# A change to a kernel

A Trainium2 kernel in raw Bass. Each change is traced through the code before it is run; then its result is given, and at the end why.

## The inputs

From the reference program:

~~~python
D_MODEL = 1024
BATCH = 1
SEQ = 1024
DEPTH = 1
DEC_BATCH = 8
DEC_SEQ = 8
PAST_LEN = 8192
PAGE_SIZE = 128
MIX_WIDTH = D_MODEL
C_CONV = MIX_WIDTH // 2
C_RWKV = MIX_WIDTH - C_CONV
HEAD_DIM = 64
N_HEADS = C_RWKV // HEAD_DIM
CONV_WIDTH = 31
D_DECAY_LORA = 64
D_AAA_LORA = 64
D_GATE_LORA = 128
D_SHIFT = 3 * C_RWKV + D_DECAY_LORA + D_AAA_LORA + D_GATE_LORA
D_IN = 2 * C_CONV + D_SHIFT
N_EXPERT_GROUPS = 4
EXPERTS_PER_GROUP = 8
TOP_K = 2
D_EXPERT = 256
RMS_EPS = 1e-6
LN_EPS = 1e-5
GN_EPS = 64e-5
RWKV_SPLITS = (C_RWKV, 2 * C_RWKV, 3 * C_RWKV, 3 * C_RWKV + D_DECAY_LORA,
               3 * C_RWKV + D_DECAY_LORA + D_AAA_LORA)
kernel_name = "hymba_conformer_rwkv7_hiermoe_step"
~~~

The reference program's inputs, by name, type and shape:

~~~text
x_prompt: float32 [1, 1024, 1024]
x_sample: float32 [8, 8, 1024]
state_conv: float32 [1, 8, 30, 512]
state_shift: float32 [1, 8, 1792]
state_wkv: float32 [1, 8, 8, 64, 64]
norm1_g: float32 [1, 1024]
w_in: float32 [1, 1024, 2816]
conv_w: float32 [1, 31, 512]
conv_b: float32 [1, 512]
conv_ln_g: float32 [1, 512]
conv_ln_b: float32 [1, 512]
mu_shift: float32 [1, 1792]
w0: float32 [1, 512]
w_decay_up: float32 [1, 64, 512]
a0: float32 [1, 512]
w_aaa_up: float32 [1, 64, 512]
w_gate_up: float32 [1, 128, 512]
k_k: float32 [1, 512]
k_a: float32 [1, 512]
r_k: float32 [1, 512]
gn_g: float32 [1, 512]
gn_b: float32 [1, 512]
w_out: float32 [1, 1024, 1024]
norm2_g: float32 [1, 1024]
w_router_group: float32 [1, 1024, 4]
b_router_group: float32 [1, 4]
w_router_expert: float32 [1, 1024, 32]
b_router_expert: float32 [1, 32]
w_exp_gate: float32 [1, 4, 8, 1024, 256]
w_exp_up: float32 [1, 4, 8, 1024, 256]
w_exp_down: float32 [1, 4, 8, 256, 1024]
norm_f_g: float32 [1024]
~~~

## The kernel

This version passes the check below. Parts that the changes do not touch are left out, as marked.

~~~python
from contextlib import ExitStack
import numpy as np
import concourse.bass as bass
from concourse import mybir
F32 = mybir.dt.float32
U32 = mybir.dt.uint32
ALU = mybir.AluOpType
ACT = mybir.ActivationFunctionType
AX = mybir.AxisListType
P = 128
D = 1024
DC = D // P
# ... lines 13 to 15 left out
N = SEQ + NS
NT = SEQ // P + 1
C = 512
# ... lines 19 to 22 left out
DS = 1792
ZT = DS // P
MT = (2 * C + DS) // P
NG, EG = 4, 8
# ... lines 27 to 37 stand in the diff
HXW = HB + SEQ + SB * (HB + ST)
ZW = 1 + SEQ + SB * (1 + ST)
# ... lines 40 to 52 left out
def hybrid_decoder_step(nc, x_prompt, x_sample, state_conv, state_shift, state_wkv, norm1_g, w_in, conv_w, conv_b,
                        conv_ln_g, conv_ln_b, mu_shift, w0, w_decay_up, a0, w_aaa_up, w_gate_up, k_k, k_a, r_k,
                        gn_g, gn_b, w_out, norm2_g, w_router_group, b_router_group, w_router_expert,
                        b_router_expert, w_exp_gate, w_exp_up, w_exp_down, norm_f_g,
                        y_prompt, y_sample, new_conv_p, new_shift_p, new_wkv_p, new_conv_s, new_shift_s, new_wkv_s):
    ctx = ExitStack()
    with ctx:
        def sb(name, shape, dt=F32):
            return ctx.enter_context(nc.sbuf_tensor(name, shape, dt))
        def sem(name):
# ... lines 63 to 73 stand in the diff
        seqmask = late[:, 3 * C:].rearrange("p (b n) -> p b n", b=SB)
        rowmask = sb("rowmask", [P, SB])
        headsum = sb("headsum", [P, P])
        headmean = sb("headmean", [P, P])
        head_sel = sb("head_sel", [P, CT, 8])
        head_back = sb("head_back", [P, CT, P])
        chmean = sb("chmean", [P, P])
        before = sb("before", [P, P])
# ... lines 82 to 87 left out
        gain = sb("gain", [P, D])
# ... lines 89 to 91 left out
        arena = sb("arena", [P, ARENA])
        def at(off, *shape):
            n = int(np.prod(shape))
            assert off + n <= ARENA, (off, n)
            v = arena[:, off:off + n]
            if len(shape) > 1:
                names = "abcdef"[:len(shape)]
                v = v.rearrange(f"p ({' '.join(names)}) -> p {' '.join(names)}",
                                **{k: s for k, s in zip(names[1:], shape[1:])})
            return v
# ... lines 102 to 104 left out
        O_HX = O_R1
        O_WIN = O_HX + CT * HXW
        O_XR = O_WIN + 6 * DC * P
        O_CO = O_XR + 5 * D
        O_EX = O_CO + CT * N
# ... lines 110 to 141 left out
        off = [O_HX]
        def take(*shape):
            v = at(off[0], *shape)
            off[0] += int(np.prod(shape))
            return v
# ... lines 147 to 156 left out
        off[0] = O_XR
# ... lines 158 to 165 left out
        off[0] = O_WIN + NT * C
# ... lines 167 to 172 left out
        off[0] = O_XN + CT * SB * P
# ... lines 174 to 188 left out
        off[0] = O_ZS + NT * D
        xn2 = [take(D) for _ in range(2)]
        x2T = [take(DC, P) for _ in range(2)]
        squares2 = take(D)
        assert off[0] <= O_XN
        def pieces(ap3, ap2, hp):
            return ((ap3[:, 0:NT - 1, hp, :], ap2[:, 0:SEQ].rearrange("p (i n) -> p i n", n=P)),
                    (ap3[:, NT - 1, hp, 0:NS], ap2[:, SEQ:N]))
        w_rt = w_da[:, 0:DC * (NG + NE)].rearrange("p (c n) -> p c n", c=DC)
# ... lines 198 to 212 stand in the diff
        r_km = take(NT)
        r_e4, r_es, r_key8 = take(NT, NG, EG), take(NT, EG), take(NT, EG)
        r_m1, r_m2, r_ex, r_den = take(NT), take(NT), take(NT), take(NT)
        r_o = take(TOPK, NT, EG)
        O_OH = off[0]
        r_oh = take(TOPK, NT, NE)
        r_m = take(NT, NE)
# ... lines 220 to 267 stand in the diff
        fin_sq = [at(O_XN + (2 * YS + 2 + s) * D, D) for s in range(2)]
        def banks(b, n=1):
            return ps[:, b:b + n, :].rearrange("p b n -> p (b n)")
# ... lines 271 to 277 left out
        x_loaded = [sem(f"x_loaded{s}") for s in range(3)]
        sq_done, ms_done, std_done, xn_done = sem("sq_done"), sem("ms_done"), sem("std_done"), sem("xn_done")
        xT_psum, xT_act, xT_dve = sem("xT_psum"), sem("xT_act"), sem("xT_dve")
        w_loaded = [sem(f"w_loaded{s}") for s in range(6)]
# ... lines 282 to 326 left out
        gate_psum, mix_done = sem("gate_psum"), sem("mix_done")
        tables2_in = sem("tables2_in")
# ... lines 329 to 337 stand in the diff
        turns_ready = sem("turns_ready")
# ... lines 339 to 366 stand in the diff
        def _(sp):
            def load_x(i):
                if i >= 3:
                    sp.wait_ge(xn_done, i - 2)
                src = x_prompt[0, i * P:(i + 1) * P, :] if i < NT - 1 else x_sample.rearrange("b t d -> (b t) d")
                sp.dma_start(x_in[i % 3][0:rows_of(i), :], src).then_inc(x_loaded[i % 3], 16)
            load_x(0)
            sp.dma_start(gain[:, :], norm1_g[0, :].partition_broadcast(P)).then_inc(gain1_in, 16)
# ... lines 375 to 391 left out
            for q, t in enumerate(ORDER):
                if q >= 6:
                    sp.wait_ge(proj_done, q - 5)
                sp.dma_start(win[q % 6][:, :, :], w_in[0, :, t * P:(t + 1) * P].rearrange("(c p) n -> p c n", p=P))\
                    .then_inc(w_loaded[q % 6], 16)
# ... lines 397 to 420 left out
            sp.dma_start(gain[:, :], norm2_g[0, :].partition_broadcast(P)).then_inc(tables2_in, 16)
            sp.dma_start(w_rt[:, :, 0:NG], w_router_group[0].rearrange("(p c) n -> p c n", c=DC)).then_inc(tables2_in, 16)
            sp.dma_start(w_rt[:, :, NG:], w_router_expert[0].rearrange("(p c) n -> p c n", c=DC)).then_inc(tables2_in, 16)
# ... lines 424 to 428 left out
            for i in range(NT):
# ... lines 430 to 432 left out
                src = x_prompt[0, i * P:(i + 1) * P, :] if i < NT - 1 else x_sample.rearrange("b t d -> (b t) d")
                sp.dma_start(xres[i % 3][0:r, :], src).then_inc(x_loaded[i % 3], 16)
# ... lines 435 to 438 left out
                        .then_inc(xn2_stored[j % 2], 16)
            for j in range(NT - 2, NT):
# ... lines 441 to 464 stand in the diff
                sp.wait_ge(fin_done, i + 1)
                dst = y_prompt[0, i * P:(i + 1) * P, :] if i < NT - 1 else y_sample.rearrange("b t d -> (b t) d")
                sp.dma_start(dst, fin[i % 2][0:r, :]).then_inc(fin_out[i % 2], 16)
            for i in range(NT):
                r = rows_of(i)
                if i >= YS:
                    sp.wait_ge(ff_done, i - YS + 1)
                sp.dma_start(yk[i % YS][0:r, :, :], y_pairs[i * P:i * P + r, :, :]).then_inc(yk_in[i % YS], 16)
# ... lines 473 to 482 left out
        def _(pool):
            step = [0]
            def link(ins):
                step[0] += 1
                ins.then_inc(pool_chain, 1)
                pool.wait_ge(pool_chain, step[0])
# ... lines 489 to 493 left out
            pool.sem_inc(const_ready, 1)
# ... lines 495 to 565 left out
            def stage_in(i, r, first=False):
# ... lines 567 to 572 left out
                pool.tensor_copy(vst[:, :, 0:r], zs[:, V0:V0 + CT, bass.ds(i * P, r)]).then_inc(c_in, 1)
# ... lines 574 to 592 left out
            stage_in(0, P, first=True)
            scaled_r_k(0, 0, P, first=True)
            rwkv_turns(pool, pool_turn)
# ... lines 596 to 605 stand in the diff
            pool.wait_ge(xn2_stored[0], 16 * ((NT + 1) // 2))
            pool.wait_ge(xn2_stored[1], 16 * (NT // 2))
            pool.wait_ge(lg_done, NT)
            def clear(s):
                for v in s:
                    ins = pool.memset(xg[v], 0.0)
                ins.then_inc(xg_zero, 1)
            clear((0, 1))
# ... lines 614 to 653 stand in the diff
        @block.scalar
        def _(act):
            def square(i):
                r = rows_of(i)
                act.wait_ge(x_loaded[i % 3], 16 * (i // 3 + 1))
# ... lines 659 to 664 left out
            def copy_T(i):
                act.wait_ge(xT_psum, i + 1)
                r = rows_of(i)
                act.activation(xnT[:, 0:4, i * P:i * P + r],
                               banks(2 * (i % 2)).rearrange("p (c n) -> p c n", c=4)[:, :, 0:r], ACT.Copy)\
                    .then_inc(xT_act, 1)
# ... lines 671 to 679 left out
            for q, t in enumerate(ORDER):
                pr = banks(3 * (q % 2), 3)
                act.wait_ge(proj_done, q + 1)
                if q < NCONV:
                    if q % 2 == 0:
                        if q >= 2:
                            act.wait_ge(hx_ready, q // 2)
                        else:
                            act.wait_ge(xn_done, NT)
                            act.wait_ge(xT_psum, NT)
                        act.activation(sig[:, :], pr[:, 0:N], ACT.Sigmoid).then_inc(sig_done, 1)
# ... lines 691 to 701 left out
                act.activation(zb[:, 0:1], stat[:, 7, 0:1], ACT.Copy).then_inc(z_ready, 1)
            act.wait_ge(zs_done, ZT)
            act.activation(zs[0:64, WA0, :], zs[0:64, WA0, :], ACT.Tanh)
            act.activation(zs[:, GL0, :], zs[:, GL0, :], ACT.Sigmoid).then_inc(tanh_done, 1)
            for h in range(2):
                act.wait_ge(tail_psum, h + 1)
                act.activation(shift_tail[0:1 + SB, h * 7 * P:(h + 1) * 7 * P], banks(6, 2)[0:1 + SB, 0:7 * P],
                               ACT.Copy).then_inc(tail_copied, 1)
# ... lines 710 to 713 left out
            for i in range(NT):
                act.wait_ge(decay_sum, i + 1)
                r = rows_of(i)
                act.activation(sgw[0:r, i, :], sgw[0:r, i, :], ACT.Sigmoid).then_inc(decay_done, 1)
# ... lines 718 to 752 left out
            def tok_copies(i, r):
                for j, (dst, b) in enumerate(((vtok, 0), (btok, 1), (ktok, 0))):
                    act.wait_ge(tok_psum, 3 * i + j + 1)
                    src = banks(b).rearrange("p (h n) -> p h n", h=CT)
# ... lines 757 to 762 left out
            def xt_copy(m):
                act.wait_ge(m_psum, m + 1)
                src = banks(4)[0:64, :].rearrange("p (h n) -> p h n", h=CT)
# ... lines 766 to 799 left out
            act.activation(s_stage[0:64, :], banks(0)[0:64, :], ACT.Copy).then_inc(fin_copied, 1)
# ... lines 801 to 834 left out
            def copy_T2(i):
                r = rows_of(i)
                act.wait_ge(xT_psum, NT + i + 1)
                if i >= 2:
                    act.wait_ge(lg_psum, i - 1)
                act.activation(x2T[i % 2][:, 0:4, 0:r], banks(4).rearrange("p (c n) -> p c n", c=4)[:, :, 0:r],
                               ACT.Copy).then_inc(xT_act, 1)
# ... lines 842 to 846 left out
            act.wait_ge(softmax_in, 1)
# ... lines 848 to 878 stand in the diff
            copy_down(0)
# ... lines 880 to 886 stand in the diff
                    act.wait_ge(ff_done, i + 1)
# ... lines 888 to 894 left out
        def _(pe):
# ... lines 896 to 909 left out
            for i in range(NT):
                r = rows_of(i)
                pe.wait_ge(xn_done, i + 1)
                if i >= 2:
                    pe.wait_ge(xT_act, i - 1)
                    pe.wait_ge(xT_dve, i - 1)
# ... lines 916 to 918 left out
                ins.then_inc(xT_psum, 1)
                if i == 3:
                    tables()
            pe.wait_ge(xT_act, NT)
            pe.wait_ge(xT_dve, NT)
            pe.wait_ge(tables_done, 1)
            for q in range(MT):
                pe.wait_ge(w_loaded[q % 6], 16 * (q // 6 + 1))
# ... lines 927 to 942 left out
            def tail(step, dst, srcs):
                if step:
                    pe.wait_ge(tail_copied, step)
# ... lines 946 to 1258 left out
            def route(i):
                r = rows_of(i)
                pe.wait_ge(xn2_done, i + 1)
                if i:
                    pe.wait_ge(xT_act, NT + i)
                    pe.wait_ge(xT_dve, NT + i)
# ... lines 1265 to 1267 left out
                ins.then_inc(xT_psum, 1)
            def logits(i):
                r = rows_of(i)
                pe.wait_ge(xT_act, NT + i + 1)
                pe.wait_ge(xT_dve, NT + i + 1)
# ... lines 1273 to 1289 left out
            pe.matmul(rk[:, 0:(NT + 1) * NE], ones[:, :], r_cum.rearrange("p i e -> p (i e)"), start=True, stop=False,
                      skip_group_check=True)
            pe.matmul(rk[:, 0:NT * NE], before[:, :], r_m.rearrange("p i e -> p (i e)"), start=False, stop=True,
                      skip_group_check=True).then_inc(rank_psum, 1)
            for k in range(TOPK):
# ... lines 1295 to 1351 stand in the diff
        def _(dve):
            step = [0]
            def link(ins):
                step[0] += 1
                ins.then_inc(dve_chain, 1)
                dve.wait_ge(dve_chain, step[0])
# ... lines 1358 to 1364 left out
            def scale(i):
# ... lines 1366 to 1370 left out
                if i >= 2:
                    dve.wait_ge(xT_psum, i - 1)
# ... lines 1373 to 1375 left out
            def copy_T(i):
                dve.wait_ge(xT_psum, i + 1)
                r = rows_of(i)
                dve.tensor_copy(xnT[:, 4:8, i * P:i * P + r],
                                banks(2 * (i % 2) + 1).rearrange("p (c n) -> p c n", c=4)[:, :, 0:r])\
                    .then_inc(xT_dve, 1)
# ... lines 1382 to 1505 left out
            def tok_copy(i, j, dst, b):
                dve.wait_ge(tok_psum, 3 * i + j + 1)
                src = banks(b).rearrange("p (h n) -> p h n", h=CT)
# ... lines 1509 to 1516 left out
            def masked_k(n, c, mask):
                dve.wait_ge(gk_psum, n + 1)
                src = banks(4 + c).rearrange("p (h e n) -> p h e n", h=CT, e=2)
# ... lines 1520 to 1531 left out
            def xt_copy():
                src = banks(5)[0:64, :].rearrange("p (h n) -> p h n", h=CT)
# ... lines 1534 to 1729 left out
            def TT(out, a, b, op):
                link(dve.tensor_tensor(out, a, b, op))
            def TS(out, a, s1, s2, op0, op1=ALU.bypass):
                link(dve.tensor_scalar(out, a, s1, s2, op0, op1))
            def RED(out, a, op):
                link(dve.tensor_reduce(out, a, AX.X, op))
            def last_dim(v, n):
                return v.unsqueeze(len(v.shape)).broadcast_to([*v.shape, n])
            def first(out, values, top, n, key):
# ... lines 1739 to 1747 left out
            dve.tensor_tensor(r_gd, gl, last_dim(r_gmax, NG), ALU.subtract).then_inc(softmax_in, 1)
# ... lines 1749 to 1781 left out
            n_thr = N // HS - 1
# ... lines 1783 to 1785 left out
            RED(r_x, r_xc, ALU.add)
            TS(r_x, r_x, 1.0, None, ALU.add)
            TS(r_s[0][:, 1, :], r_x, 0.0, None, ALU.add)
            a, b = r_s
            for d in (1, 2, 4, 8, 16):
                fa = a.rearrange("p a n -> p (a n)")
                TT(b[:, 1, :], fa[:, NE:], fa[:, NE - d:2 * NE - d], ALU.add)
                a, b = b, a
# ... lines 1794 to 1884 stand in the diff
                                                   op1=ALU.add)
                    if k == 0:
                        link(ins)
                ins.then_inc(ff_done, 1)
            def last_mean_square(i):
                r = rows_of(i)
                dve.wait_ge(sq_done, 2 * NT + i + 1)
                dve.tensor_scalar(stat[0:r, 1, i:i + 1], stat[0:r, 0, i:i + 1], 1.0 / D, RMS_EPS, ALU.mult, ALU.add)\
                    .then_inc(ms_done, 1)
            def last_scale(i):
# ... lines 1895 to 1902 left out
                dve.scalar_tensor_tensor(out=fin[i % 2][0:r, :], in0=hres[0:r, i, :], scalar=stat[0:r, 3, i:i + 1],
                                         in1=gain_f[0:r, :], op0=ALU.mult, op1=ALU.mult).then_inc(fin_done, 1)
# ... lines 1905 to 1918 left out
def kernel(**inputs):
# ... lines 1920 to 1925 left out
    for name in _INS:
        a = _np.ascontiguousarray(inputs[name])
        arrays[f"in_{name}_dram"] = a
        args.append(nc.dram_tensor(f"in_{name}_dram", a.shape, _mybir.dt.from_np(a.dtype), kind="ExternalInput").ap())
    for i, (shape, dtype) in enumerate(_OUTS):
        dt = _mybir.dt.from_np(_np.dtype(dtype))
        args.append(nc.dram_tensor(f"out_{i}_dram", shape, dt, kind="ExternalOutput").ap())
# ... lines 1933 to 1935 left out
~~~

## The check

Each version is built for the chip and then run in the instruction-level simulator with its race detector on. The run must end, and the outputs must be finite and agree with the reference within bounds. A version can fail by a data race, a semaphore race, a deadlock, NaN or inf, wrong values, a read of memory that it has not written, or a refusal by the build. The simulator fills memory that was never written with NaN and refuses most reads of bytes that still belong to an earlier tile.

## Change 1, to the kernel above

~~~diff
--- before.py
+++ after.py
@@ -27,11 +27,11 @@
 NE = NG * EG
 F = 256
 TOPK = 2
-UN = 2
+UT = 4
 HS = P // 2
 RW = 4
 NUNIT = NE + (N * TOPK - NE) // HS
-NPAIR = -(-NUNIT // (2 * UN)) * UN
+NUP = -(-NUNIT // UT) * UT
 RMS_EPS, LN_EPS, GN_EPS = 1e-6, 1e-5, 64e-5
 LOGW = -float(np.exp(-0.5))
 BIG = 1.0e30
@@ -63,11 +63,12 @@
             return ctx.enter_context(nc.semaphore(name))
         xn2_rows = nc.dram_tensor("xn2_rows", (N, D), F32, kind="Internal").ap()
         y_rows = nc.dram_tensor("y_rows", (N * TOPK, D), F32, kind="Internal").ap()
+        y_halves = y_rows.rearrange("r (h d) -> (r h) d", h=2)
         ident = sb("ident", [P, P])
-        tri_cum = sb("tri_cum", [P, 2, 2, 64])
+        masks = sb("masks", [P, 512])
+        tri_cum = masks[:, 0:256].rearrange("p (a b n) -> p a b n", a=2, b=2)
+        mask_ar, mask_ar8 = (masks[:, k:k + 128].rearrange("p (a n) -> p a n", a=2) for k in (256, 384))
         tri_cum8 = sb("tri_cum8", [NS, 2, 64])
-        mask_ar = sb("mask_ar", [P, 2, 64])
-        mask_ar8 = sb("mask_ar8", [P, 2, 64])
         mask_lv = sb("mask_lv", [P, LV, 64])
         mask_lv0t = sb("mask_lv0t", [P, 64])
         late = sb("late", [P, 4 * C])
@@ -198,15 +199,15 @@
         b_rt = w0_all[:, 0:NG + NE]
         lg = at(O_EX, NT, NG + NE)
         O_RT = O_ZS + NT * D + 2 * D
-        NCOL = NPAIR
+        NCOL = NUP // 2
         off[0] = O_EX + 330
         r_desc = take(EG)
         r_thr = take(N // HS - 1)
-        r_pthr = take(NCOL - 1)
         r_rthr = take(NE // RW)
         r_iots = take(P)
-        r_iotc = take(2 * NCOL)
-        r_val = take(2, NT, TOPK)
+        r_iotc = take(NUP)
+        r_val = take(NT)
+        r_pid = take(1)
         assert off[0] <= O_EX + 640
         off[0] = O_CO
         r_gmax, r_pg, r_gd, r_key4, r_g1 = take(NT), take(NT), take(NT, NG), take(NT, NG), take(NT, NG)
@@ -220,48 +221,45 @@
         r_cum = take(NT + 1, NE)
         r_c = take(NT + 1, NE)
         r_tmp = take(TOPK, NT, NE)
-        r_eq = take(NT, NCOL)
         r_xc = take(NE, N // HS - 1)
         r_s = [take(2, NE) for _ in range(2)]
         r_x = take(NE)
         assert off[0] <= O_EX
-        r_tc = at(O_OH, 2 * NCOL, NE)
-        r_pc = at(O_OH, NE, NCOL - 1)
-        r_ac = at(O_OH, RW, NCOL, NE // RW)
-        r_ar = at(O_OH + RW * NCOL * (NE // RW), RW, NCOL)
+        r_tc = at(O_OH, NUP, NE)
         off[0] = O_CO
-        r_te = take(2 * NCOL)
-        r_fl = take(2 * NCOL)
-        r_fc = at(O_OH, 2 * NCOL, NE // RW)
+        r_te = take(NUP)
+        r_fl = take(NUP)
+        r_fc = at(O_OH, NUP, NE // RW)
         r_n = take(2)
-        assert off[0] <= O_OH and 2 * NCOL * NE <= 2 * TOPK * NT * NE + NT * NE + 2 * (NT + 1) * NE + NT * NCOL
-        r_rank, r_base, r_pair, r_slot = (at(O_RT + 32 * k, TOPK * NT) for k in range(4))
+        assert off[0] <= O_OH and NUP * NE <= 2 * TOPK * NT * NE + NT * NE + 2 * (NT + 1) * NE             + NE * (N // HS - 1)
+        r_rank, r_base, r_unit, r_slot = (at(O_RT + 32 * k, TOPK * NT) for k in range(4))
         off[0] = O_RT + 128
-        r_qc = take(TOPK * NT, NCOL - 1)
-        r_f = take(2, NCOL)
-        r_z = take(2, NCOL)
+        r_qc = take(TOPK * NT, N // HS - 1)
+        r_f = take(NUP)
+        r_k1 = take(NUP)
+        r_z = take(NUP)
+        r_g = take(NUP)
+        r_ph = take(1)
         r_os = [take(NT, P), at(O_EX + 640, NT, P)]
         assert off[0] <= O_XN
-        r_ot = [at(O_OH, NT, 2, NCOL), at(O_OH + NT * 2 * NCOL, NT, 2, NCOL)]
-        assert O_OH + 2 * NT * 2 * NCOL <= O_EX
+        r_ot = [at(O_OH, NT, NUP), at(O_OH + NT * NUP, NT, NUP)]
+        assert O_OH + 2 * NT * NUP <= O_EX
         WSZ = 3 * DC * F
         off[0] = O_ZS + NT * D
-        xg = [late[:, s * D:(s + 1) * D] for s in range(UN)]
-        ye, gain_f = gain[:, :], xg[0]
+        xg = [late[:, s * D:(s + 1) * D] for s in range(2)]
+        ye = [gain[:, 0:512], gain[:, 512:], masks[:, :], head_back.rearrange("p c n -> p (c n)")]
+        gain_f = xg[0]
         xgT = [take(DC, P) for _ in range(2)]
-        gu_b = [take(2 * DC * F)]
+        wgu = [take(2, DC, F)]
         O_W = off[0]
+        wring = at(O_W, RW, WSZ)
         assert O_W >= O_XN and O_W + RW * WSZ <= O_CO
-        wring = at(O_W, RW, WSZ)
-        wring_gu = at(O_W, RW, 3, DC, F)
-        wring_d = at(O_W, RW, 3, 2, D)
         off[0] = O_W + RW * WSZ
-        gu_b.append(take(2 * DC * F))
-        down_b = take(2, D)
-        gs, gu = take(F), take(F)
-        hT = take(2, P)
-        g_idx = [sb(f"g_idx{s}", [P, 1], U32) for s in range(UN)]
-        s_idx = [sb(f"s_idx{s}", [P, 1], U32) for s in range(2)]
+        wgu.append(take(2, DC, F))
+        wd = take(2, D)
+        gs, gu, hT = take(P), take(P), take(P)
+        g_idx = [sb(f"g_idx{s}", [P, 1], U32) for s in range(2)]
+        s_idx = [sb(f"s_idx{s}", [P, 1], U32) for s in range(UT)]
         YS = 3
         yk = [at(O_XN + s * 2 * D, TOPK, D) for s in range(YS)]
         fin = [at(O_XN + (2 * YS + s) * D, D) for s in range(2)]
@@ -329,9 +327,10 @@
         o_psum, h_done, xn2_done = sem("o_psum"), sem("h_done"), sem("xn2_done")
         xn2_stored = [sem(f"xn2_stored{s}") for s in range(2)]
         lg_psum, lg_done = sem("lg_psum"), sem("lg_done")
-        idx = sb("idx", [P, 2, NCOL], U32)
-        unit_slot = sb("unit_slot", [1, 2 * NCOL], U32)
-        arrivals = sb("arrivals", [1, RW, NCOL], U32)
+        g_rows = sb("g_rows", [P, NCOL], U32)
+        s_rows = sb("s_rows", [P, NUP], U32)
+        unit_slot = sb("unit_slot", [1, NUP], U32)
+        unit_need = sb("unit_need", [1, NUP], U32)
         expert_ends = sb("expert_ends", [1, NE], U32)
         last_turn = sb("last_turn", [1, 1], U32)
         w_k = shift0[:, :, :].rearrange("p t b -> p (t b)")[:, 0:TOPK * NT].rearrange("p (k i) -> p k i", k=TOPK)
@@ -339,28 +338,33 @@
         iota_done, softmax_in, softmax_done = sem("iota_done"), sem("softmax_in"), sem("softmax_done")
         cum_done, rank_psum, onehot_done, onehot_used, idx_done = (sem(n) for n in (
             "cum_done", "rank_psum", "onehot_done", "onehot_used", "idx_done"))
-        wx_in = w_loaded[0:RW]
-        wx_0 = [16 * len(range(s, MT, 6)) for s in range(RW)]
-        pair_here, gu_copied, down_copied = sem("pair_here"), sem("gu_copied"), sem("down_copied")
+        wgu_in = w_loaded[0:RW]
+        wgu_0 = [16 * len(range(s, MT, 6)) for s in range(RW)]
+        wd_in = [w_loaded[4], w_loaded[5], x_loaded[0], x_loaded[1]]
+        wd_0 = 16 * (NT // 3)
+        assert [len(range(s, MT, 6)) for s in (4, 5)] == [NT // 3, NT // 3]
+        gu_here, down_here, gu_copied, down_copied = (sem(n) for n in ("gu_here", "down_here", "gu_copied",
+                                                                       "down_copied"))
         xg_zero = sem("xg_zero")
         pool_past_waits = sem("pool_past_waits")
         gi_ready, si_ready = sem("gi_ready"), sem("si_ready")
-        xg_in = [sem(f"xg_in{s}") for s in range(UN)]
-        ye_out = sem("ye_out")
+        xg_in = [sem(f"xg_in{s}") for s in range(2)]
+        ye_out = [sem(f"ye_out{s}") for s in range(UT)]
         gu_psum, gs_done, gmul_done, hx_done, ht_psum, ht_done = (sem(n) for n in (
             "gu_psum", "gs_done", "gmul_done", "hx_done", "ht_psum", "ht_done"))
         yd_psum, ye_act, ye_dve = sem("yd_psum"), sem("ye_act"), sem("ye_dve")
-        yk_in = [sem(f"yk_in{s}") for s in range(YS)]
+        yk_in = w_loaded[0:YS]
+        yk_0 = [wgu_0[s] + 32 * (NE // RW) for s in range(YS)]
         ff_done, fin_done = sem("ff_done"), sem("fin_done")
         fin_out = [sem(f"fin_out{s}") for s in range(2)]
         def expert_turns(engine, step):
             engine.wait_ge(turns_ready, 1)
-            tail = engine.value_load(last_turn[0:1, 0:1], min_val=NE // (2 * UN) - 2, max_val=NPAIR // UN - 2)
+            tail = engine.value_load(last_turn[0:1, 0:1], min_val=NE // UT - 2, max_val=NUP // UT - 2)
             with engine.Fori(0, tail) as t:
-                for s in range(UN):
-                    step(t, s, 3)
-            for k in range(2 * UN):
-                step(tail + k // UN, k % UN, 3 - k)
+                for j in range(UT):
+                    step(t, j, UT + 3)
+            for k in range(2 * UT):
+                step(tail + k // UT, k % UT, 2 * UT - 1 - k)
             return tail
         block = ctx.enter_context(nc.Block())
         @block.sync
@@ -441,24 +445,47 @@
                 sp.wait_ge(xn2_done, j + 1)
                 sp.dma_start(xn2_rows[j * P:j * P + rows_of(j), :], xn2[j % 2][0:rows_of(j), :])\
                     .then_inc(xn2_stored[j % 2], 16)
-            def load_expert(e):
-                for part, (w, m) in enumerate(((w_exp_gate, DC), (w_exp_up, DC), (w_exp_down, 2))):
-                    src = w[0].rearrange("g e (p c) n -> (g e) p (c n)", c=m)
+            def load_gate_up(e):
+                for part, w in enumerate((w_exp_gate, w_exp_up)):
+                    src = w[0].rearrange("g e (p c) n -> (g e) p (c n)", c=DC)
                     sp.dma_start(wring[:, e % RW, part * DC * F:(part + 1) * DC * F], src[e])\
-                        .then_inc(wx_in[e % RW], 16)
+                        .then_inc(wgu_in[e % RW], 16)
+            def load_down(e):
+                src = w_exp_down[0].rearrange("g e (c p) n -> (g e) p c n", c=2)
+                sp.dma_start(wring[:, e % RW, 2 * DC * F:].rearrange("p (c n) -> p c n", c=2), src[e])\
+                    .then_inc(wd_in[e % RW], 16)
+            def gate_up_arrived(e):
+                sp.wait_ge(wgu_in[e % RW], wgu_0[e % RW] + 32 * (e // RW + 1))
+                sp.sem_inc(gu_here, 1)
+            def down_arrived(e):
+                sp.wait_ge(wd_in[e % RW], wd_0 + 16 * (e // RW + 1))
+                sp.sem_inc(down_here, 1)
             sp.wait_ge(o_psum, NT)
             sp.wait_ge(h_done, NT)
             for e in range(RW):
-                load_expert(e)
+                load_gate_up(e)
+                load_down(e)
+            gate_up_arrived(0)
+            down_arrived(0)
             sp.wait_ge(turns_ready, 1)
-            tail_sp = sp.value_load(last_turn[0:1, 0:1], min_val=NE // (2 * UN) - 2, max_val=NPAIR // UN - 2)
+            tail_sp = sp.value_load(last_turn[0:1, 0:1], min_val=NE // UT - 2, max_val=NUP // UT - 2)
             for e in range(RW, NE):
-                pairs_done = sp.value_load(expert_ends[0:1, e - RW:e - RW + 1], min_val=1, max_val=NPAIR)
-                sp.wait_ge(yd_psum, pairs_done)
-                load_expert(e)
-            sp.wait_ge(yd_psum, tail_sp * UN + 2 * UN - 1)
+                units_done = sp.value_load(expert_ends[0:1, e - RW:e - RW + 1], min_val=1, max_val=NUP)
+                sp.wait_ge(gu_copied, units_done)
+                load_gate_up(e)
+                gate_up_arrived(e - RW + 1)
+                sp.wait_ge(down_copied, units_done)
+                load_down(e)
+                down_arrived(e - RW + 1)
+            for e in range(NE - RW + 1, NE):
+                gate_up_arrived(e)
+                down_arrived(e)
+            all_units = tail_sp * UT + 2 * UT
+            scattered = tail_sp * 16 + 32
+            sp.wait_ge(yd_psum, all_units)
             sp.dma_start(gain_f, norm_f_g.partition_broadcast(P)).then_inc(tables2_in, 16)
-            sp.wait_ge(ye_out, tail_sp * (16 * UN) + 32 * UN)
+            for j in range(UT):
+                sp.wait_ge(ye_out[j], scattered)
             y_pairs = y_rows.rearrange("(n k) d -> n k d", k=TOPK)
             def result_out(i):
                 r = rows_of(i)
@@ -596,10 +623,9 @@
             x1t(2 * (NT - 1), 0)
             pool.wait_ge(fin_psum, CT + 1)
             for v, pattern, base, cm in ((r_desc, [[-1, EG]], EG, 0), (r_thr, [[HS, N // HS - 1]], HS, 0),
-                                         (r_pthr, [[P, NCOL - 1]], P, 0), (r_rthr, [[RW, NE // RW]], RW, 0),
-                                         (r_iots, [[1, P]], 0, 0), (r_iotc, [[1, 2 * NCOL]], 0, 0),
-                                         (r_val[:, 0, :, :], [[TOPK * P, NT], [1, TOPK]], 1, TOPK),
-                                         (r_val[:, 1, :, :], [[P, NT], [0, TOPK]], 1, 1)):
+                                         (r_rthr, [[RW, NE // RW]], RW, 0),
+                                         (r_iots, [[0, 2], [1, HS]], 0, 0), (r_iotc, [[1, NUP]], 0, 0),
+                                         (r_val, [[P, NT]], 1, 1), (r_pid, [[0, 1]], 0, 1)):
                 ins = pool.iota(v, pattern=pattern, base=base, channel_multiplier=cm,
                                 allow_small_or_imprecise_dtypes=True)
             ins.then_inc(iota_done, 1)
@@ -614,40 +640,30 @@
             pool.wait_ge(idx_done, 1)
             pool.wait_ge(xg_zero, 1)
             def gather(u, s):
-                pool.tensor_copy(g_idx[s][:, :], idx[:, 1, bass.ds(u, 1)]).then_inc(gi_ready, 1)
+                pool.tensor_copy(g_idx[s][:, :], g_rows[:, bass.ds(u, 1)]).then_inc(gi_ready, 1)
                 pool.wait_ge(gi_ready, u + 1)
                 pool.sem_inc(pool_past_waits, 1)
                 pool.indirect_dma_start(out=xg[s], out_offset=None, in_=xn2_rows,
                                         in_offset=bass.IndirectOffsetOnAxis(ap=g_idx[s][:, :], axis=0),
                                         bounds_check=N - 1, oob_is_err=False).then_inc(xg_in[s], 16)
-            def weights_here(v):
-                counts = [pool.value_load(arrivals[0:1, w, bass.ds(v, 1)], min_val=wx_0[w],
-                                          max_val=wx_0[w] + 48 * (NE // RW)) for w in range(RW)]
-                for w in range(RW):
-                    pool.wait_ge(wx_in[w], counts[w])
-                pool.sem_inc(pair_here, 1)
-            def scatter(u, s):
-                pool.wait_ge(ye_act, u + 1)
-                pool.wait_ge(ye_dve, u + 1)
-                pool.tensor_copy(s_idx[s][:, :], idx[:, 0, bass.ds(u, 1)]).then_inc(si_ready, 1)
+            def scatter(u, turn, j):
+                pool.wait_ge((ye_act, ye_dve)[j % 2], 2 * turn + j // 2 + 1)
+                pool.tensor_copy(s_idx[j][:, :], s_rows[:, bass.ds(u, 1)]).then_inc(si_ready, 1)
                 pool.wait_ge(si_ready, u + 1)
                 pool.sem_inc(pool_past_waits, 1)
-                pool.indirect_dma_start(out=y_rows, out_offset=bass.IndirectOffsetOnAxis(ap=s_idx[s][:, :], axis=0),
-                                        in_=ye, in_offset=None, bounds_check=N * TOPK - 1, oob_is_err=False)\
-                    .then_inc(ye_out, 16)
-            def pool_step(turn, s, ahead):
-                u = UN * turn + s
-                if ahead >= 3:
-                    pool.wait_ge(xT_psum, 2 * NT + u + 2)
-                    gather(u + 3, (s + 1) % UN)
-                if ahead >= 2:
-                    weights_here(u + 2)
-                scatter(u, s)
+                pool.indirect_dma_start(out=y_halves, out_offset=bass.IndirectOffsetOnAxis(ap=s_idx[j][:, :], axis=0),
+                                        in_=ye[j], in_offset=None, bounds_check=2 * N * TOPK - 1, oob_is_err=False)\
+                    .then_inc(ye_out[j], 16)
+            def pool_step(turn, j, left):
+                u = UT * turn + j
+                if j % 2 == 0 and left >= 7:
+                    pair = 2 * turn + j // 2
+                    pool.wait_ge(xT_psum, 2 * NT + pair + 2)
+                    gather(pair + 3, (j // 2 + 1) % 2)
+                scatter(u, turn, j)
             for u in range(2):
                 gather(u, u)
             pool.wait_ge(turns_ready, 1)
-            for u in range(2):
-                weights_here(u)
             pool.wait_ge(xT_psum, 2 * NT + 1)
             gather(2, 0)
             expert_turns(pool, pool_step)
@@ -848,31 +864,33 @@
             act.activation(r_gd, r_gd, ACT.Exp).then_inc(softmax_done, 1)
             act.wait_ge(softmax_in, 2)
             act.activation(r_ex, r_ex, ACT.Exp).then_inc(softmax_done, 1)
-            def sigmoid(u, s):
+            def sigmoid(u, j):
                 act.wait_ge(gu_psum, u + 1)
                 act.wait_ge(hx_done, u)
-                act.activation(gs, banks(s % 2)[:, 0:F], ACT.Sigmoid).then_inc(gs_done, 1)
-            def copy_xg(u, s):
-                act.wait_ge(xT_psum, 2 * NT + u + 1)
-                act.activation(xgT[s % 2][:, 0:4, :], banks(2).rearrange("p (c n) -> p c n", c=4), ACT.Copy)\
+                act.activation(gs, banks(j % 2)[:, 0:P], ACT.Sigmoid).then_inc(gs_done, 1)
+            def copy_xg(pair, s):
+                act.wait_ge(xT_psum, 2 * NT + pair + 1)
+                act.activation(xgT[s][:, 0:4, :], banks(2).rearrange("p (c n) -> p c n", c=4), ACT.Copy)\
                     .then_inc(xT_act, 1)
             def copy_down(v):
-                act.wait_ge(pair_here, v + 1)
+                need = act.value_load(unit_need[0:1, bass.ds(v, 1)], min_val=1, max_val=NE)
+                slot = act.value_load(unit_slot[0:1, bass.ds(v, 1)], min_val=0, max_val=RW - 1)
                 act.wait_ge(yd_psum, v)
-                slot = act.value_load(unit_slot[0:1, bass.ds(2 * v + 1, 1)], min_val=0, max_val=RW - 1)
-                act.activation(down_b.rearrange("p c n -> p (c n)"),
+                act.wait_ge(down_here, need)
+                act.activation(wd.rearrange("p c n -> p (c n)"),
                                wring[:, bass.ds(slot, 1), 2 * DC * F:].rearrange("p a n -> p (a n)"), ACT.Copy)\
                     .then_inc(down_copied, 1)
-            def act_step(turn, s, ahead):
-                u = UN * turn + s
-                if ahead >= 1:
-                    sigmoid(u + 1, s + 1)
-                if ahead >= 2:
-                    copy_xg(u + 2, s)
-                act.wait_ge(yd_psum, u + 1)
-                act.wait_ge(ye_out, 16 * u)
-                act.activation(ye[:, 0:512], banks(5), ACT.Copy).then_inc(ye_act, 1)
-                if ahead >= 1:
+            def act_step(turn, j, left):
+                u = UT * turn + j
+                if left >= 1:
+                    sigmoid(u + 1, j + 1)
+                if j % 2 == 0:
+                    if left >= 5:
+                        copy_xg(2 * turn + j // 2 + 2, (j // 2) % 2)
+                    act.wait_ge(yd_psum, u + 1)
+                    act.wait_ge(ye_out[j], 16 * turn)
+                    act.activation(ye[j], banks(5), ACT.Copy).then_inc(ye_act, 1)
+                if left >= 1:
                     copy_down(u + 1)
             copy_xg(0, 0)
             act.wait_ge(turns_ready, 1)
@@ -880,7 +898,7 @@
             sigmoid(0, 0)
             copy_xg(1, 1)
             tail_act = expert_turns(act, act_step)
-            act.wait_ge(yd_psum, tail_act * UN + 2 * UN)
+            act.wait_ge(yd_psum, tail_act * UT + 2 * UT)
             for i in range(NT + 1):
                 if i < NT:
                     r = rows_of(i)
@@ -1295,57 +1313,53 @@
                 pe.wait_ge(onehot_done, k + 1)
                 for i in range(NT):
                     r = rows_of(i)
-                    ins = pe.matmul(banks(6)[:, 0:2 * NCOL], r_os[k][0:r, i, :], r_ot[k][0:r, i, :, :].rearrange(
-                        "p a n -> p (a n)"), start=(k + i == 0), stop=(k + i == TOPK + NT - 2))
+                    ins = pe.matmul(banks(6)[:, k * NUP:(k + 1) * NUP], r_os[k][0:r, i, :], r_ot[k][0:r, i, :],
+                                    start=(i == 0), stop=(i == NT - 1))
             ins.then_inc(onehot_used, 1)
-            def transpose_rows(u, turn, v):
-                pe.wait_ge(xg_in[v % UN], 16 * (turn + v // UN) + 16)
+            def transpose_rows(pair, turn, s):
+                pe.wait_ge(xg_in[s % 2], 16 * (turn + s // 2) + 16)
+                if s:
+                    pe.wait_ge(xT_act, 2 * NT + pair)
+                    pe.wait_ge(xT_dve, 2 * NT + pair)
                 for c in range(DC):
                     ins = pe.transpose(banks(2 + c // 4)[:, (c % 4) * P:(c % 4 + 1) * P],
-                                       xg[v % UN][:, c * P:(c + 1) * P], ident[:, :])
+                                       xg[s % 2][:, c * P:(c + 1) * P], ident[:, :])
                 ins.then_inc(xT_psum, 1)
-            def slot_a(u):
-                return pe.value_load(unit_slot[0:1, bass.ds(2 * u, 1)], min_val=0, max_val=RW - 1)
-            def gate_up(u, turn, v):
-                slot = slot_a(u)
-                pe.wait_ge(xT_act, 2 * NT + u + 1)
-                pe.wait_ge(xT_dve, 2 * NT + u + 1)
-                pe.wait_ge(gu_copied, u + 1)
-                gu_v = gu_b[v % 2].rearrange("p (w c f) -> p w c f", w=2, c=DC)
-                for c in range(DC):
-                    pe.matmul(banks(v % 2)[0:HS, :], xgT[v % 2][:, c, 0:HS],
-                              wring_gu[:, bass.ds(slot, 1), 0:2, c, :].rearrange("p a w f -> p (a w) f"),
-                              start=(c == 0), stop=(c == DC - 1))
-                    ins = pe.matmul(banks(v % 2)[HS:P, :], xgT[v % 2][:, c, HS:P], gu_v[:, :, c, :],
-                                    start=(c == 0), stop=(c == DC - 1))
-                ins.then_inc(gu_psum, 1)
-            def pe_step(turn, s, ahead):
-                u = UN * turn + s
-                if ahead >= 1:
-                    gate_up(u + 1, turn, s + 1)
+            def gate_up(u, pair, j, chunks):
+                tok = slice(HS * (j % 2), HS * (j % 2) + HS)
+                if 0 in chunks:
+                    if j % 2 == 0:
+                        pe.wait_ge(xT_act, 2 * NT + pair + 1)
+                        pe.wait_ge(xT_dve, 2 * NT + pair + 1)
+                    pe.wait_ge(gu_copied, u + 1)
+                for c in chunks:
+                    for h in range(2):
+                        ins = pe.matmul(banks(j % 2)[HS * h:HS * h + HS, 0:2 * P], xgT[(j // 2) % 2][:, c, tok],
+                                        wgu[j % 2][:, :, c, h * P:(h + 1) * P], start=(c == 0), stop=(c == DC - 1))
+                if DC - 1 in chunks:
+                    ins.then_inc(gu_psum, 1)
+            def pe_step(turn, j, left):
+                u = UT * turn + j
+                next_pair = 2 * turn + (j + 1) // 2
+                if left >= 1:
+                    gate_up(u + 1, next_pair, j + 1, range(0, 5))
                 pe.wait_ge(hx_done, u + 1)
+                pe.transpose(banks(4)[:, (j % 2) * P:(j % 2 + 1) * P], gu, ident[:, :]).then_inc(ht_psum, 1)
+                if left >= 1:
+                    gate_up(u + 1, next_pair, j + 1, range(5, DC))
+                if j % 2 == 0 and left >= 5:
+                    transpose_rows(2 * turn + j // 2 + 2, turn, j // 2 + 2)
+                pe.wait_ge(ht_done, u + 1)
+                pe.wait_ge((ye_act, ye_dve)[j % 2], 2 * turn + j // 2)
+                pe.wait_ge(down_copied, u + 1)
                 for c in range(2):
-                    ins = pe.transpose(banks(4)[:, c * P:(c + 1) * P], gu[:, c * P:(c + 1) * P], ident[:, :])
-                ins.then_inc(ht_psum, 1)
-                if ahead >= 2:
-                    transpose_rows(u + 2, turn, s + 2)
-                slot = slot_a(u)
-                pe.wait_ge(ht_done, u + 1)
-                pe.wait_ge(ye_act, u)
-                pe.wait_ge(ye_dve, u)
-                pe.wait_ge(down_copied, u + 1)
-                for half in range(2):
-                    cols = slice(half * 512, half * 512 + 512)
-                    for c in range(2):
-                        pe.matmul(banks(5 + half)[0:HS, :], hT[:, c, 0:HS],
-                                  wring_d[:, bass.ds(slot, 1), 2, c, cols].rearrange("p a n -> p (a n)"),
-                                  start=(c == 0), stop=(c == 1))
-                        ins = pe.matmul(banks(5 + half)[HS:P, :], hT[:, c, HS:P], down_b[:, c, cols],
-                                        start=(c == 0), stop=(c == 1))
+                    for h in range(2):
+                        ins = pe.matmul(banks(5 + j % 2)[HS * h:HS * h + HS, :], hT[:, HS * c:HS * c + HS],
+                                        wd[:, c, h * 512:h * 512 + 512], start=(c == 0), stop=(c == 1))
                 ins.then_inc(yd_psum, 1)
             transpose_rows(0, 0, 0)
             pe.wait_ge(turns_ready, 1)
-            gate_up(0, 0, 0)
+            gate_up(0, 0, 0, range(DC))
             transpose_rows(1, 0, 1)
             expert_turns(pe, pe_step)
         @block.vector
@@ -1794,91 +1808,90 @@
             upto = a[:, 1, :]
             TT(r_x, upto, r_x, ALU.subtract)
             pick(r_base, per_expert(r_x))
-            link(dve.scalar_tensor_tensor(out=r_slot, in0=r_base, scalar=float(HS), in1=r_rank, op0=ALU.mult, op1=ALU.add))
-            TT(r_qc, last_dim(r_slot, NCOL - 1), r_pthr.unsqueeze(1).broadcast_to([P, TOPK * NT, NCOL - 1]), ALU.is_ge)
-            RED(r_pair, r_qc, ALU.add)
-            link(dve.scalar_tensor_tensor(out=r_slot, in0=r_pair, scalar=-float(P), in1=r_slot, op0=ALU.mult, op1=ALU.add))
+            TT(r_qc, last_dim(r_rank, n_thr), r_thr.unsqueeze(1).broadcast_to([P, TOPK * NT, n_thr]), ALU.is_ge)
+            RED(r_unit, r_qc, ALU.add)
+            link(dve.scalar_tensor_tensor(out=r_slot, in0=r_unit, scalar=-float(HS), in1=r_rank, op0=ALU.mult, op1=ALU.add))
+            TT(r_unit, r_unit, r_base, ALU.add)
             for k in range(TOPK):
-                slot, tile = (v.rearrange("p (k i) -> p k i", k=TOPK)[:, k, :] for v in (r_slot, r_pair))
+                slot, unit = (v.rearrange("p (k i) -> p k i", k=TOPK)[:, k, :] for v in (r_slot, r_unit))
                 dve.tensor_tensor(r_os[k], r_iots.unsqueeze(1).broadcast_to([P, NT, P]), last_dim(slot, P),
                                   ALU.is_equal)
-                TT(r_eq, r_iotc[:, 0:NCOL].unsqueeze(1).broadcast_to([P, NT, NCOL]), last_dim(tile, NCOL), ALU.is_equal)
-                for a in range(2):
-                    ins = dve.tensor_tensor(r_ot[k][:, :, a, :], r_eq, last_dim(r_val[:, a, :, k], NCOL), ALU.mult)
-                ins.then_inc(onehot_done, 1)
-                if k == 0:
-                    dve.wait_ge(onehot_done, 1)
+                TT(r_ot[k], r_iotc.unsqueeze(1).broadcast_to([P, NT, NUP]), last_dim(unit, NUP), ALU.is_equal)
+                dve.tensor_tensor(r_ot[k], r_ot[k], last_dim(r_val, NUP), ALU.mult).then_inc(onehot_done, 1)
+            TS(r_ph, r_pid, float(HS), None, ALU.is_ge)
             dve.wait_ge(onehot_used, 1)
-            link(dve.tensor_copy(r_f, banks(6)[:, 0:2 * NCOL].rearrange("p (a n) -> p a n", a=2)))
+            link(dve.tensor_copy(r_k1, banks(6)[:, NUP:2 * NUP]))
+            TT(r_f, banks(6)[:, 0:NUP], r_k1, ALU.add)
             TS(r_z, r_f, 0.0, 65536.0, ALU.is_equal, ALU.mult)
-            TS(r_f, r_f, -1.0, None, ALU.add)
-            TT(r_f, r_f, r_z, ALU.add)
-            link(dve.tensor_copy(idx[:, :, :], r_f))
+            link(dve.scalar_tensor_tensor(out=r_f, in0=r_f, scalar=-1.0, in1=r_z, op0=ALU.add, op1=ALU.add))
+            f_pair = r_f.rearrange("p (u h) -> p u h", h=2)
+            for h in range(2):
+                link(dve.tensor_copy(g_rows[h * HS:h * HS + HS, :], f_pair[h * HS:h * HS + HS, :, h]))
             dve.sem_inc(idx_done, 1)
-            TT(r_tc, upto.unsqueeze(1).broadcast_to([P, 2 * NCOL, NE]), last_dim(r_iotc, NE), ALU.is_le)
+            TS(r_k1, r_k1, 0.0, 2.0, ALU.is_gt, ALU.mult)
+            link(dve.scalar_tensor_tensor(out=r_g, in0=r_f, scalar=4.0, in1=r_k1, op0=ALU.mult, op1=ALU.add))
+            TS(r_g, r_g, r_ph, None, ALU.add)
+            link(dve.tensor_copy(s_rows[:, :], r_g))
+            TT(r_tc, upto.unsqueeze(1).broadcast_to([P, NUP, NE]), last_dim(r_iotc, NE), ALU.is_le)
             RED(r_te, r_tc, ALU.add)
             TS(r_te, r_te, float(NE - 1), None, ALU.min)
             n_r = NE // RW
-            TT(r_fc, last_dim(r_te, n_r), r_rthr.unsqueeze(1).broadcast_to([P, 2 * NCOL, n_r]), ALU.is_ge)
+            TT(r_fc, last_dim(r_te, n_r), r_rthr.unsqueeze(1).broadcast_to([P, NUP, n_r]), ALU.is_ge)
             RED(r_fl, r_fc, ALU.add)
             link(dve.scalar_tensor_tensor(out=r_fl, in0=r_fl, scalar=-float(RW), in1=r_te, op0=ALU.mult, op1=ALU.add))
             link(dve.tensor_copy(unit_slot[:, :], r_fl[0:1, :]))
-            upper = r_te.rearrange("p (u h) -> p u h", h=2)[:, :, 1]
-            for w in range(RW):
-                TS(r_ar[:, w, :], upper, float(RW - w), None, ALU.add)
-            TT(r_ac, last_dim(r_ar, n_r), r_rthr.unsqueeze(1).unsqueeze(1).broadcast_to([P, RW, NCOL, n_r]), ALU.is_ge)
-            RED(r_ar, r_ac, ALU.add)
-            for w in range(RW):
-                TS(r_ar[:, w, :], r_ar[:, w, :], 48.0, float(wx_0[w]), ALU.mult, ALU.add)
-            link(dve.tensor_copy(arrivals[:, :, :], r_ar[0:1, :, :]))
-            TS(r_x, upto, 0.5, None, ALU.mult)
-            TT(r_pc, last_dim(r_x, NCOL - 1), r_iotc[:, 0:NCOL - 1].unsqueeze(1).broadcast_to([P, NE, NCOL - 1]), ALU.is_gt)
-            RED(r_x, r_pc, ALU.add)
-            link(dve.tensor_copy(expert_ends[:, :], r_x[0:1, :]))
-            n_t = NPAIR // UN
-            TS(r_tc[:, 0, 0:n_t], r_iotc[:, 0:n_t], 2.0 * UN, None, ALU.mult)
+            TS(r_te, r_te, 1.0, None, ALU.add)
+            link(dve.tensor_copy(unit_need[:, :], r_te[0:1, :]))
+            link(dve.tensor_copy(expert_ends[:, :], upto[0:1, :]))
+            n_t = NUP // UT
+            TS(r_tc[:, 0, 0:n_t], r_iotc[:, 0:n_t], float(UT), None, ALU.mult)
             TS(r_tc[:, 0, 0:n_t], r_tc[:, 0, 0:n_t], upto[:, NE - 1:NE], None, ALU.is_lt)
             RED(r_n[:, 0:1], r_tc[:, 0, 0:n_t], ALU.add)
             TS(r_n[:, 0:1], r_n[:, 0:1], -2.0, None, ALU.add)
             dve.tensor_copy(last_turn[:, :], r_n[0:1, 0:1]).then_inc(turns_ready, 1)
-            def copy_xg(u, s):
-                dve.wait_ge(xT_psum, 2 * NT + u + 1)
-                dve.tensor_copy(xgT[s % 2][:, 4:8, :], banks(3).rearrange("p (c n) -> p c n", c=4)).then_inc(xT_dve, 1)
-            def copy_gate_up(v, s, first=False):
-                dve.wait_ge(pair_here, v + 1)
+            def copy_xg(pair, s):
+                dve.wait_ge(xT_psum, 2 * NT + pair + 1)
+                dve.tensor_copy(xgT[s][:, 4:8, :], banks(3).rearrange("p (c n) -> p c n", c=4)).then_inc(xT_dve, 1)
+            def copy_gate_up(v, j, first=False):
+                need = dve.value_load(unit_need[0:1, bass.ds(v, 1)], min_val=1, max_val=NE)
+                slot = dve.value_load(unit_slot[0:1, bass.ds(v, 1)], min_val=0, max_val=RW - 1)
                 if not first:
                     dve.wait_ge(gu_psum, v - 1)
-                slot = dve.value_load(unit_slot[0:1, bass.ds(2 * v + 1, 1)], min_val=0, max_val=RW - 1)
-                dve.tensor_copy(gu_b[s % 2], wring[:, bass.ds(slot, 1), 0:2 * DC * F].rearrange("p a n -> p (a n)"))\
+                dve.wait_ge(gu_here, need)
+                dve.tensor_copy(wgu[j % 2].rearrange("p w c f -> p (w c f)"),
+                                wring[:, bass.ds(slot, 1), 0:2 * DC * F].rearrange("p a n -> p (a n)"))\
                     .then_inc(gu_copied, 1)
-            def hidden(u, s):
-                bank = banks(s % 2)
+            def hidden(u, j):
+                bank = banks(j % 2)
                 dve.wait_ge(gs_done, u + 1)
-                dve.tensor_tensor(gs, bank[:, 0:F], gs, ALU.mult).then_inc(gmul_done, 1)
+                dve.tensor_tensor(gs, bank[:, 0:P], gs, ALU.mult).then_inc(gmul_done, 1)
                 dve.wait_ge(gmul_done, u + 1)
-                dve.tensor_tensor(gu.rearrange("q (c p) -> q p c", c=2), bank[:, F:2 * F].rearrange(
-                    "q (p c) -> q p c", c=2), gs.rearrange("q (p c) -> q p c", c=2), ALU.mult).then_inc(hx_done, 1)
-            def dve_step(turn, s, ahead):
-                u = UN * turn + s
+                dve.wait_ge(ht_psum, u)
+                dve.tensor_tensor(gu, bank[:, P:2 * P], gs, ALU.mult).then_inc(hx_done, 1)
+            def dve_step(turn, j, left):
+                u = UT * turn + j
                 dve.wait_ge(ht_psum, u + 1)
-                dve.tensor_copy(hT, banks(4)[:, 0:F].rearrange("p (c n) -> p c n", c=2)).then_inc(ht_done, 1)
-                if ahead >= 2:
-                    copy_xg(u + 2, s)
-                    copy_gate_up(u + 2, s)
-                if ahead >= 1:
-                    hidden(u + 1, s + 1)
-                dve.wait_ge(yd_psum, u + 1)
-                dve.wait_ge(ye_out, 16 * u)
-                dve.tensor_copy(ye[:, 512:], banks(6)).then_inc(ye_dve, 1)
+                dve.tensor_copy(hT, banks(4)[:, (j % 2) * P:(j % 2 + 1) * P]).then_inc(ht_done, 1)
+                if left >= 1:
+                    hidden(u + 1, j + 1)
+                if j % 2 == 0 and left >= 5:
+                    copy_xg(2 * turn + j // 2 + 2, (j // 2) % 2)
+                if left >= 3:
+                    copy_gate_up(u + 3, j + 3)
+                if j % 2:
+                    dve.wait_ge(yd_psum, u + 1)
+                    dve.wait_ge(ye_out[j], 16 * turn)
+                    dve.tensor_copy(ye[j], banks(6)).then_inc(ye_dve, 1)
             copy_xg(0, 0)
             copy_gate_up(0, 0, first=True)
             copy_gate_up(1, 1, first=True)
             hidden(0, 0)
             copy_xg(1, 1)
+            copy_gate_up(2, 2)
             expert_turns(dve, dve_step)
             def combine(i):
                 r = rows_of(i)
-                dve.wait_ge(yk_in[i % YS], 16 * (i // YS + 1))
+                dve.wait_ge(yk_in[i % YS], yk_0[i % YS] + 16 * (i // YS + 1))
                 for k in range(TOPK):
                     ins = dve.scalar_tensor_tensor(out=hres[0:r, i, :], in0=yk[i % YS][0:r, k, :],
                                                    scalar=w_k[0:r, k, i:i + 1], in1=hres[0:r, i, :], op0=ALU.mult,
~~~

### Trace

1. The diff, hunk by hunk.
   - Constants: `UT = 4`, `NUP` for units. N = 1088, so NUNIT = 32 + 2144 // 64 = 65 and NUP = 68.
   - `masks` [P, 512] now holds `tri_cum`, `mask_ar` and `mask_ar8`; `y_halves` views `y_rows` as half rows.
   - Routing scratch: `r_unit`, `r_k1`, `r_g`, `r_ph`, `r_pid`; `r_ot` has NUP columns.
   - Expert buffers: `wgu` ×2, `wd`, four `ye` tiles over `gain`, `masks` and `head_back`, and four `s_idx`.
   - Semaphores: `wgu_in` on `w_loaded[0:4]`; `wd_in` on `w_loaded[4]`, `w_loaded[5]`, `x_loaded[0]`, `x_loaded[1]`, all with base `wd_0`; new `gu_here`, `down_here`, `ye_out[4]`; `yk_in` on `w_loaded[0:3]`.
   - SP: separate gate/up and down loads and arrivals.
   - Pool: gathers per pair, scatters per unit. ACT: sigmoid, xg copy, down copy, even `ye`. PE: one-hot groups in bank 6, gate/up in banks 0/1, hidden transpose in bank 4, down in banks 5/6. DVE: index arithmetic, weight copy, odd `ye`.

2. Index arithmetic. `r_thr` has 16 thresholds, 64 to 1024, so the largest rank, 1087, gives unit offset 16 and slot 63. `r_iots` repeats 0..63 over both halves. `r_val` is 128i + p + 1. An empty slot becomes 0 + 65536 - 1 = 65535, out of bounds for the gather; 4 × 65535 is also out of bounds for the 4352 half rows. A used slot gives 4·token + 2·k + half, and `y_halves` row 2·(2·token + k) + half is the same number. Closed.

3. Bank 6 one-hot: columns 0:68 for k=0, then 68:136 for k=1. Does the second group's `start=(i == 0)` spoil the first? It clears written bits, not data, as the Trainium skill's PSUM page states, and the first group has issued its last matmul. The data stays. Closed.

4. Expert mathematics. Gate/up output is partition h·64 + token, columns 0:128 gate and 128:256 up. After the transpose, `hT[:, HS*c:HS*c+HS]` is f half c by tokens. `wd` is loaded as `(c p) n -> p c n`, row c·128 + p, which matches. The two halves of a bank's output are in different quadrants, so their `start` flags are independent.

5. Buffers on the loop. Is `wgu[j % 2]` overwritten early? `copy_gate_up(v)` waits `gu_psum` ≥ v - 1, so unit v - 2 has finished. `gu` is guarded by `dve.wait_ge(ht_psum, u)`. `gs` is guarded by `hx_done`. Banks 0/1: `gate_up(u+1)` follows the previous step's `hx_done` wait of u, so `hidden(u-1)` has read the bank. `xgT[s]`: ACT's copy of pair+2 follows `sigmoid(u+1)`, which waits `gu_psum` u + 2. All hold.

6. Gathers: 3 in the prologue, 2 per looped turn, and one in the tail (left = 7 only at k = 0), total 2·tail + 4, which is the pair count. `ye[j]` waits `ye_out[j]` ≥ 16·turn, and the scatter reuses `s_idx[j]` only after that copy. These counts agree.

7. Can SP and DVE block each other when each expert has one unit? `copy_gate_up(u+3)` needs `gu_here` u + 4. SP posts it after `down_copied` ≥ u + 2, which ACT reaches after `yd_psum` u + 1. PE's down matmul for u needs `ht_done` u + 1, which DVE issues earlier in the same step. No cycle is seen.

8. Arrival bases for gate/up. MT = 22: `w_loaded[0..3]` were loaded 4 times each, base 64. `gate_up_arrived(e)` waits 64 + 32·(e // 4 + 1), both parts. `yk_0` adds 32·8 for the eight experts of each slot. Correct.

9. Arrival bases for down. `wd_0 = 16 * (NT // 3)` = 48. For `w_loaded[4]` (q = 4, 10, 16) and `w_loaded[5]` (5, 11, 17), three loads give 48, which the assert checks. What has reached `x_loaded[0]` and `x_loaded[1]`? `load_x(i)` posts `x_loaded[i % 3]` for the first pass over x, whose consumers wait `16 * (i // 3 + 1)`: tiles 0, 3, 6 give 48. The later loop `for i in range(NT):` also has `sp.dma_start(xres[i % 3][0:r, :], src).then_inc(x_loaded[i % 3], 16)`: three more, 48 more. That loop stands before the expert loads in SP's program. The base in force is therefore 96 for those two semaphores, while the code uses 48.

10. Consequence, first trip. `load_down(2)` posts `wd_in[2]`, which is `x_loaded[0]`. `down_arrived(2)` waits 48 + 16·1 = 64. The second x pass has already brought it to 96, so the wait is met before this transfer has landed, and `sp.sem_inc(down_here, 1)` brings `down_here` to 3. Expert 3 on `x_loaded[1]` has the same numbers.

11. Does another line cover the transfer? `copy_down(v)` waits `yd_psum`, then `down_here` ≥ need = 3 for expert 2, and reads `wring[:, slot 2, 2*DC*F:]`. `gate_up_arrived(2)` waits only `w_loaded[2]`, the gate and up transfers. The Trainium skill's DMA page says only the full increment of a transfer shows that its data landed, and that two DMAs on one queue are not ordered. The wait on `down_here` does not order the write of expert 2's down weights before ACT's read.

12. Middle trips: expert 6 waits 80 and expert 10 waits 96, both already met; expert 14 waits 112, which expert 2's transfer alone can supply. The waits remain three loads behind to the end, so later reads may also take an older expert's weights.

13. Weighing. The index arithmetic, tile layout and other counts hold. The down-arrival wait on two of the four ring slots is satisfied early on every schedule, leaving ACT's read of `wring` unordered with the DMA write. The first unit of expert 2 meets this first; stale values and ambiguous semaphore increments come later. The forecast is a data race between the down-weight DMA and ACT's copy into `wd`.

Verdict before the run: it fails with a data race (chance of passing: 4 in 100).

### Result

The version failed with a data race.

~~~text
RaceCondition: Single-core race (core 0)
READ(arena) without proper synchronization with prior op WRITE(arena) that updates x_loaded1 to 112, but this READ only waited on x_loaded1 >= 96. The prior op is SDMA packets on HWDGE queue of SP (qSPDynamicHW) engines 0,1,2,3,4,5,6,7,8,9,10,11,12,13,14,15 (#114 on engine 0).
Prior Instruction I-215 :  SP DMACopy out=[dt.float32@arena_set+37888:[[46864, 128], [1024, 2], [1, 1024]]] in=[dt.float32@in_w_exp_down_dram_set+786432:[[1024, 128], [131072, 2], [1, 1024]]] queue=qSPDynamicHW mode=Copy oob_is_err=True cce_op=AluOpType.bypass single_packet=False ant_dge_precooked=True  update:S[x_loaded1]+=16
Current Instruction I-2434 : ACT Activation out=[dt.float32@arena_set+44032:[[46864, 128], [1, 2048]]] in=[dt.float32@arena_set:R[Activation_tmp_2432][[46864, 128], [1, 2048]], 0, 1, 0] func=ActivationFunctionType.Copy  update:S[down_copied]++1
~~~

## Trying a fix

Steps 9 to 11 found it, for expert 3 as for expert 2. I-215 reads offset 786432, 3 × 262144, so it is expert 3's down load, raising `x_loaded1` from 96 to 112. I-2434 is ACT's copy, ordered only after 96. `wd_0` must be 96 for both `x_loaded` semaphores.

~~~diff
--- before.py
+++ after.py
@@ -342,5 +342,5 @@
         wgu_0 = [16 * len(range(s, MT, 6)) for s in range(RW)]
         wd_in = [w_loaded[4], w_loaded[5], x_loaded[0], x_loaded[1]]
-        wd_0 = 16 * (NT // 3)
+        wd_0 = [16 * (NT // 3), 16 * (NT // 3), 32 * (NT // 3), 32 * (NT // 3)]
         assert [len(range(s, MT, 6)) for s in (4, 5)] == [NT // 3, NT // 3]
         gu_here, down_here, gu_copied, down_copied = (sem(n) for n in ("gu_here", "down_here", "gu_copied",
@@ -459,5 +459,5 @@
                 sp.sem_inc(gu_here, 1)
             def down_arrived(e):
-                sp.wait_ge(wd_in[e % RW], wd_0 + 16 * (e // RW + 1))
+                sp.wait_ge(wd_in[e % RW], wd_0[e % RW] + 16 * (e // RW + 1))
                 sp.sem_inc(down_here, 1)
             sp.wait_ge(o_psum, NT)
~~~

Expert 2 and expert 3 now wait for 112, the full count after both passes over x and their own transfer, and each later load adds 16. SP posts `down_here` only then, which orders ACT's read and the next write to the slot. The longer wait closes no cycle, since the transfer waited for is always issued earlier in SP's program. The remaining risk is a second fault in the new pipeline, such as a reused table or a wrong value, hidden by this race. Chance of passing: 86 in 100.

The patched version passed the check.

The pass confirms that base 96 on the two `x_loaded` slots, used through `wd_0[e % RW]`, removes the reported race and that no second fault stood behind it in this check; the patched version was not run on a chip. It cures the fault: each down load is awaited at its own full count. It gives up no part of the change. The assert still checks only the two `w_loaded` bases. The factor 32 rests on two passes over x: the loop of the second is printed, but of the first only `load_x` and the call `load_x(0)` are, and its later calls stand in left-out lines. For `x_loaded[1]` the message bears it out, since expert 3's load raises that semaphore to 112.

## Why change 1 failed

The rule comes from the DMA page: bytes are known to have landed once the full increment of their own transfer has arrived. Before the change, `weights_here` gave that order, because all three parts of an expert went to `w_loaded[0:RW]`, with the base `wx_0` counted per slot and 48 added for each expert. A chip can be harmed too: stale down weights may be copied into `wd`. No chip run shows it.

The trace in hindsight. Steps 9 and 10 decided it: the base in force against the one in the code, and a wait already met before the transfer landed.

A false step: 13, "The first unit of expert 2 meets this first"; the race was reported at expert 3. Why the checker did not stop at expert 2, whose numbers are the same, is not settled.

The recounts in 2, 6, 8 and 12 hold: 4352 half rows, 2·tail + 4 gathers, base 64, and waits of 80, 96 and 112. The patched version keeps the index arithmetic, loop and buffer order, so the closings in 2 to 7 stand for the simulator. Step 12's stale weights were not seen in a run; the per-slot bases remove that three-load lag.

To carry over. When a change reuses a semaphore for new DMA arrivals, add up every earlier increment to each reused semaphore, later passes over the same ring included, before trusting one shared base.
